# A change to a kernel

A Trainium2 kernel in raw Bass. Each change is traced through the code before it is run; then its result is given, and at the end why.

## The inputs

From the reference program:

~~~python
D_MODEL = 1024
BATCH = 1
SEQ = 1024
DEPTH = 1
HEAD_DIM = 64
D_MIX = D_MODEL
SSM_GROUP = 16
SSM_WIDTH = D_MIX // 4
SSM_GROUPS = SSM_WIDTH // SSM_GROUP
SSM_STATE = 64
DSA_HEADS = (D_MIX - SSM_WIDTH) // (2 * HEAD_DIM)
FOX_HEADS = DSA_HEADS
DSA_WIDTH = DSA_HEADS * HEAD_DIM
FOX_WIDTH = FOX_HEADS * HEAD_DIM
DSA_PATTERNS = ((128, 1), (512, 4), (2048, 16))
DSA_BLOCK = 128
FOX_BLOCK = 128
D_FF = ((8 * D_MODEL // 3 + 255) // 256) * 256
IN_SIZES = (SSM_WIDTH, 3 * DSA_WIDTH, 3 * FOX_WIDTH, FOX_HEADS)
N_IN = sum(IN_SIZES)
RMS_EPS = 1e-6
kernel_name = 'hybrid_s5_dilated_fox_block'
_drawn_inputs = setup_inputs
def setup_inputs(seed: int = 0) -> dict:
    key = jax.random.key(seed)
    ks = jax.random.split(key, 24)
    f32 = jnp.float32
    L, D, G, P, C = DEPTH, D_MODEL, SSM_GROUPS, SSM_STATE, SSM_GROUP
    def nrm(k, shape, scale):
        return jax.random.normal(k, shape, f32) * scale
    def gain(k, shape):
        return 1.0 + 0.02 * jax.random.normal(k, shape, f32)
    n_idx = jnp.arange(P, dtype=f32)
    return {
        'x': jax.random.normal(ks[0], (BATCH, SEQ, D), f32),
        'g_pre_mix': gain(ks[1], (L, D)),
        'w_in': nrm(ks[2], (L, D, N_IN), D ** -0.5),
        'b_f': 1.0 + 3.0 * jax.random.uniform(ks[3], (L, FOX_HEADS), f32),
        'ssm_log_dt': jax.random.uniform(ks[4], (L, G), f32, math.log(1e-3), math.log(1e-1)),
        'ssm_a_re': -0.5 + 0.01 * jax.random.normal(ks[5], (L, G, P), f32),
        'ssm_a_im': math.pi * n_idx + 0.01 * jax.random.normal(ks[6], (L, G, P), f32),
        'ssm_b_re': nrm(ks[7], (L, G, P, C), (2 * C) ** -0.5),
        'ssm_b_im': nrm(ks[8], (L, G, P, C), (2 * C) ** -0.5),
        'ssm_c_re': nrm(ks[9], (L, G, C, P), (2 * P) ** -0.5),
        'ssm_c_im': nrm(ks[10], (L, G, C, P), (2 * P) ** -0.5),
        'ssm_d': nrm(ks[11], (L, SSM_WIDTH), 1.0),
        'w_glu': nrm(ks[12], (L, SSM_WIDTH, SSM_WIDTH), SSM_WIDTH ** -0.5),
        'b_glu': nrm(ks[13], (L, SSM_WIDTH), 0.01),
        'g_mix': gain(ks[14], (L, D_MIX)),
        'w_out': nrm(ks[15], (L, D_MIX, D), D_MIX ** -0.5),
        'g_post_mix': gain(ks[16], (L, D)),
        'g_pre_ffn': gain(ks[17], (L, D)),
        'w_gate_up': nrm(ks[18], (L, D, 2 * D_FF), D ** -0.5),
        'w_down': nrm(ks[19], (L, D_FF, D), D_FF ** -0.5),
        'g_post_ffn': gain(ks[20], (L, D)),
    }
def setup_inputs(seed=0):
    import zlib
    import numpy as np
    out = dict(_drawn_inputs(seed))
    spreads = {}
    factors = {'ssm_a_re': 8.0,
     'ssm_b_re': 3.358,
     'ssm_b_im': 3.402,
     'ssm_c_re': 3.332,
     'ssm_c_im': 3.374,
     'b_glu': 8.0,
     'g_mix': 3.541,
     'g_post_mix': 3.493,
     'g_pre_ffn': 3.466,
     'g_post_ffn': 5.126}
    for name, (base, spread) in spreads.items():
        noise = np.random.default_rng([zlib.crc32(name.encode()), seed]).standard_normal(out[name].shape)
        drawn = base * np.exp(spread * noise) if base else spread * noise
        out[name] = __import__('jax').numpy.asarray(drawn.astype(out[name].dtype))
    for name, factor in factors.items():
        out[name] = (out[name] * factor).astype(out[name].dtype)
    return out
~~~

## The kernel

This version passes the check below. Parts that the changes do not touch are left out, as marked.

~~~python
import math
from contextlib import ExitStack
import numpy as np
import concourse.bass as bass
from concourse import mybir
P = 128
D = 1024
SEQ = 1024
KT = D // P
NT = SEQ // P
HALF = 512
DH = 64
# ... lines 13 to 15 left out
TS = 8
NC = SEQ // TS
NJ = G // 2
ATT_W = NH * DH
D_FF = 2816
FT = D_FF // P
PARTS = (8, 8, 6)
UF = SSM_W + NH
VW = 256
NV = 2 * ATT_W // VW
EPS = 1e-6
MASKED = -1e30
QB = 2
UNITS = NT // QB
ORDER = (3, 0, 2, 1)
PLACE = tuple(ORDER.index(g) for g in range(UNITS))
LNC_W = SEQ - P + QB * P
PCS = UNITS * (UNITS + 1) // 2
PR_W = QB * QB * P * PCS
C_QK = 0
C_OUT = C_QK + 4 * NH // 2
C_OUT2 = C_OUT + KT
C_FFN = C_OUT2 + KT
class NormSemaphores:
    def __init__(self, sem, name):
        self.sums = sem(name + "_sums")
        self.mean = sem(name + "_mean")
        self.seed = sem(name + "_seed")
        self.rstd = sem(name + "_rstd")
class SquareSemaphores:
    def __init__(self, sem, name):
        self.sq = sem(name + "_sq")
        self.added = sem(name + "_added")
def block_kernel(nc, x_t, gains, w_uf, w_v, w_stream, w_last, s_par, s_bc, rows, w_glu, b_f,
                 lnc_dram, out_t):
    f32, f32r, bf16 = mybir.dt.float32, mybir.dt.float32r, mybir.dt.bfloat16
    ALU, ACT, AX = mybir.AluOpType, mybir.ActivationFunctionType, mybir.AxisListType
    ctx = ExitStack()
    with ctx:
        qk_dram = nc.dram_tensor("qk_scratch", (2, 4, NH // 2, P, SEQ), f32, kind="Internal").ap()
        v_dram = nc.dram_tensor("v_scratch", (2 * NH, P, NT, DH), f32, kind="Internal").ap()
        cum_dram = nc.dram_tensor("cum_scratch", (NH, SEQ), f32, kind="Internal").ap()
        x2_dram = nc.dram_tensor("x2_scratch", (P, KT, SEQ), f32, kind="Internal").ap()
        qk_heads = qk_dram.rearrange("x a c (b d) n -> x a (c b) d n", b=2)
        def sem(name):
            return ctx.enter_context(nc.semaphore(name))
        def sem_list(name, n):
            return [sem(f"{name}{i}") for i in range(n)]
        par_in, bc_in, gains_in, bf_in, wg_in, row_in, lnc_in = (sem(n) for n in (
            "par_in", "bc_in", "gains_in", "bf_in", "wg_in", "row_in", "lnc_in"))
        ln_done = sem("ln_done")
        x_in, uf_in = sem_list("x_in", KT), sem_list("uf_in", KT // 2)
        ones_set, ident_set, ident2_set = sem("ones_set"), sem("ident_set"), sem("ident2_set")
        dve_chain, pool_chain, dve_waited = sem("dve_chain"), sem("pool_chain"), sem("dve_waited")
        w_loaded = sem_list("w_loaded", 2)
        w_high, w_split, mm_done, evacuated = (sem(n) for n in ("w_high", "w_split", "mm_done", "evacuated"))
        x_high, x_split, sq_x, sq_added, uf_high, uf_split, uf_mm, uf_copied, uf_scaled = (sem(n) for n in (
            "x_high", "x_split", "sq_x", "sq_added", "uf_high", "uf_split", "uf_mm", "uf_copied", "uf_scaled"))
        v_in, v_high_done, v_split, v_mm, v_scaled, v_out = (sem(n) for n in (
            "v_in", "v_high_done", "v_split", "v_mm", "v_scaled", "v_out"))
        f_mm, f_abs, f_exp, f_ln, f_cum, cum_out = (sem(n) for n in (
            "f_mm", "f_abs", "f_exp", "f_ln", "f_cum", "cum_out"))
        qk_high, qk_low, qk_out = sem("qk_high"), sem("qk_low"), sem_list("qk_out", 2)
        par_act, par_dve, powers, ut_mm, ut_out, mt_done, mb_mm, mb_out = (sem(n) for n in (
            "par_act", "par_dve", "powers", "ut_mm", "ut_out", "mt_done", "mb_mm", "mb_out"))
        d_done, e_done, kl_mm, kl_out, tz_zero, tz_in, x_mm, h_done, du_done, y_mm, y_sum = (sem(n) for n in (
            "d_done", "e_done", "kl_mm", "kl_out", "tz_zero", "tz_in", "x_mm", "h_done", "du_done", "y_mm", "y_sum"))
        gelu_done, gt_mm, gt_out, glu_mm, glu_sum, glu_sig, y_gated, y_ssm_sq = (sem(n) for n in (
            "gelu_done", "gt_mm", "gt_out", "glu_mm", "glu_sum", "glu_sig", "y_gated", "y_ssm_sq"))
        staged, values_in, fb_in = sem_list("staged", 2), sem_list("values_in", 2), sem("fb_in")
# ... lines 86 to 93 stand in the diff
            "zn", "x2_done", "h2_high", "h2_split", "x2_out", "x2_again"))
        silu_done, hf_done, hid_high, hid_low = (sem(n) for n in ("silu_done", "hf_done", "hid_high", "hid_low"))
        ze, out_done, out_done_pool, z_gained, out_stored = (sem(n) for n in (
            "ze", "out_done", "out_done_pool", "z_gained", "out_stored"))
        n1s_norm, n1_norm, nm_norm, no_norm, nf_norm, ne_norm = (NormSemaphores(sem, n) for n in (
            "n1s", "n1", "nm", "no", "nf", "ne"))
        zo_squares, h2_squares, ff_squares = (SquareSemaphores(sem, n) for n in ("zo", "h2", "ff"))
        def due(count):
            return not isinstance(count, int) or count > 0
        def sb(name, shape, dt=f32):
            return ctx.enter_context(nc.sbuf_tensor(name, shape, dt))
        def region(name, nbytes, *phases):
            out = {}
            for tensors in phases:
                with ExitStack() as phase:
                    for n, shape, dt in tensors:
                        out[n] = phase.enter_context(nc.sbuf_tensor(n, shape, dt))
            ctx.enter_context(nc.sbuf_tensor(name, [P, nbytes], mybir.dt.uint8))
            return out
        KB = 1024
        r1 = region("operand_region", 64 * KB,
                    [("op_hi", [P, KT, SEQ], f32r), ("op_lo", [P, KT, SEQ], f32r)],
                    [("sc", [P, QB, SEQ], f32), ("pr", [P, PR_W], f32), ("fb", [P, SEQ], f32),
                     ("ot", [P, 2, QB * P], f32), ("y_sq", [P, 2, NT, DH], f32),
                     ("y_sq_sum", [P, 2, NT, DH], f32)],
                    [("x2r", [P, KT, SEQ], f32), ("sq3", [P, 2, SEQ], f32), ("acc3", [P, SEQ], f32),
                     ("n3", [P, 2, SEQ], f32)])
        op_hi, op_lo = r1["op_hi"], r1["op_lo"]
        sc, pr, fb, ot, y_sq, y_sq_sum = (r1[n] for n in ("sc", "pr", "fb", "ot", "y_sq", "y_sq_sum"))
        r2 = region("hidden_region", 64 * KB,
                    [("ufh", [P, KT, UF], f32r), ("ufl", [P, KT, UF], f32r), ("uf_raw", [P, KT, UF], f32),
                     ("acc1", [P, SEQ], f32), ("vh", [P, 2, KT, VW], f32r), ("vl", [P, 2, KT, VW], f32r)],
                    [("dre", [P, NJ, TS + 1, CH], f32), ("dim", [P, NJ, TS + 1, CH], f32),
                     ("ere", [P, NJ, NC], f32), ("eim", [P, NJ, NC], f32), ("pt", [P, 2, NJ, (TS + 1) * CH], f32),
                     ("ut", [P, G, NC], f32),
                     ("tz", [P, G, P], f32), ("mt", [P, 2, NJ, P], f32), ("mb", [P, 2, NJ, P], f32),
                     ("wg", [P, 2, SSM_W], f32), ("row", [P, 2, SSM_W], f32)],
                    [("qa", [P, 2, SEQ], f32r), ("ql", [P, 2, SEQ], f32r), ("ks", [P, 2, SEQ], f32r),
                     ("vs", [P, 2, NT, P], f32r), ("pth", [P, 4, 2, QB * P], f32r),
                     ("ptl", [P, 4, 2, QB * P], f32r), ("vv", [P, 2, NT, DH], f32), ("lnc", [P, LNC_W], f32)],
                    [("x2", [P, KT, SEQ], f32), ("sq2", [P, 2, SEQ], f32), ("acc2", [P, SEQ], f32),
                     ("acc2b", [P, SEQ], f32), ("n2", [P, 2, SEQ], f32), ("sq2b", [P, 2, HALF], f32),
                     ("nf_rstd", [P, HALF], f32)],
                    [("hid_hi", [P, 8, SEQ], f32r), ("hid_lo", [P, 8, SEQ], f32r)])
        ufh, ufl, vh, vl, uf_raw, acc1 = (r2[n] for n in ("ufh", "ufl", "vh", "vl", "uf_raw", "acc1"))
        dre, dim_, ere, eim, ut, tz, mt, mb, pt, wg, row = (r2[n] for n in
            ("dre", "dim", "ere", "eim", "ut", "tz", "mt", "mb", "pt", "wg", "row"))
        qa, ql, ks, vs, pth, ptl, vv, lnc = (r2[n] for n in ("qa", "ql", "ks", "vs", "pth", "ptl", "vv", "lnc"))
        x2, sq2, acc2, acc2b, n2, sq2b, nf_rstd = (r2[n] for n in (
            "x2", "sq2", "acc2", "acc2b", "n2", "sq2b", "nf_rstd"))
        hid_hi, hid_lo = r2["hid_hi"], r2["hid_lo"]
        r3 = region("sum_region", 32 * KB,
                    [("xt", [P, KT, SEQ], f32)],
                    [("vst", [P, NV, NT, VW], f32)],
                    [("hs", [P, 2, NJ, NC], f32), ("qk_hi", [P, 2, SEQ], f32r), ("qko", [P, 2, SEQ], f32),
                     ("yn", [P, TS, SSM_W], f32)],
                    [("skip_lo", [P, 16 * KB], mybir.dt.uint8), ("qk_lo", [P, 2, SEQ], f32r)],
                    [("skip_fz", [P, 24 * KB], mybir.dt.uint8), ("fz", [NH, 2, SEQ], f32)],
                    [("ya", [P, NT, 2 * NH, DH], f32)],
                    [("z", [P, KT, SEQ], f32)])
        xt, vst, hs, qk_hi, qk_lo, qko, yn, fz, ya, z = (r3[n] for n in
            ("xt", "vst", "hs", "qk_hi", "qk_lo", "qko", "yn", "fz", "ya", "z"))
        r4 = region("chunk_region", 16 * KB,
                    [("w_hi", [P, 2, KT, P], f32r), ("w_lo", [P, 2, KT, P], f32r)],
                    [("sq1", [P, 2, SEQ], f32), ("n1", [P, 2, SEQ], f32)])
        w_hi, w_lo, sq1, n1 = (r4[n] for n in ("w_hi", "w_lo", "sq1", "n1"))
        w_raw = sb("w_raw", [P, 2, KT, P])
        r5 = region("small_region", 4 * TS * UF + 64,
                    [("ug", [P, G, TS, CH], f32), ("fl", [P, TS, NH], f32)],
                    [("tg", [P, SEQ], f32), ("hf", [P, SEQ], f32)])
# ... lines 164 to 167 left out
        ident2 = sb("ident2", [P, DH])
# ... lines 169 to 289 left out
        def _(sync):
# ... lines 291 to 305 left out
            for w in range(NV):
                sync.wait_ge(v_scaled, NT * (w + 1))
                for h in range(4):
                    sync.dma_start(v_dram[4 * w + h], vst[:, w, :, h * DH:(h + 1) * DH]).then_inc(v_out, 16)
# ... lines 310 to 346 left out
            sync.wait_ge(pv_done, 2 * NH * 10)
# ... lines 348 to 411 left out
        def y_bank(g, r):
            return ps[:, 6 + PLACE[g] % 2, QB * P + r * DH:QB * P + (r + 1) * DH]
        @block.scalar
        def _(act):
# ... lines 416 to 512 left out
            def exp_row(i, j, g, r):
# ... lines 514 to 516 left out
                if due(u - 3):
                    act.wait_ge(y_done, u - 3)
# ... lines 519 to 521 left out
            def pt_high(i, j, g, b):
                pc, slot = piece(i, j, g, b), slot_of(j, g, b)
                if due(pc - 3):
                    act.wait_ge(pv_done, pc - 3)
# ... lines 526 to 528 left out
            def ot_copy(i, j, g):
                if due(unit(i, j, g) - 1):
                    act.wait_ge(yt_mm, unit(i, j, g) - 1)
                act.wait_ge(pv_done, piece(i, j, g, g) + 1)
                act.activation(ot[:, PLACE[g] % 2, :], outputs_bank(g), ACT.Copy).then_inc(ot_done, 1)
# ... lines 534 to 640 left out
        def _(dve):
# ... lines 642 to 773 left out
            def evacuate_qk(c, m, j):
                if due(m * 32):
                    dve.wait_ge(qk_out[j], m * 32)
                for h in range(2):
                    dve.wait_ge(mm_done, c * 2 + (h + 1))
                    dve.scalar_tensor_tensor(out=qko[:, j, half(h)], in0=ps[:, 2 * j + h, :],
                                             scalar=DH ** -0.5 if j == 0 else 1.0, in1=rb[:, half(h)],
                                             op0=ALU.mult, op1=ALU.mult).then_inc(evacuated, 1)
            def qk_step(c, m, j, n):
                ahead(split_low, dve, c, m, j)
                evacuate_qk(c, m, j)
            ahead(split_low, dve, 0, 0, 0)
            dve.wait_ge(v_out, 16 * 4 * NV)
            dve.wait_ge(v_mm, NV * NT)
            tt(u1, a_re, b_re, ALU.mult)
            link(tt(u2, a_im, b_im, ALU.mult))
            link(tt(m_re, u1, u2, ALU.subtract))
            evacuate_qk(0, 0, 0)
            ahead(split_low, dve, 1, 0, 1)
            tt(u1, a_re, b_im, ALU.mult)
            link(tt(u2, a_im, b_re, ALU.mult))
            tt(m_im, u1, u2, ALU.add).then_inc(mt_done, 1)
            evacuate_qk(1, 0, 1)
            qk_step(2, 1, 0, 2)
            dve.wait_ge(f_ln, 1)
            link(dve.tensor_scalar(fz[:, 0, :], fz[:, 0, :], 0.0, None, ALU.min))
            link(tt(fz[:, 1, :], fz[:, 1, :], fz[:, 0, :], ALU.subtract))
            dve.tensor_tensor_scan(out=fz[:, 0, :], data0=ones[0:NH, 0:1].to_broadcast((NH, SEQ)), data1=fz[:, 1, :],
                                   initial=0.0, op0=ALU.mult, op1=ALU.add).then_inc(f_cum, 1)
            qk_step(3, 1, 1, 3)
            ahead(split_low, dve, 4, 2, 0)
            dve.wait_ge(x_mm, 1)
            dve.wait_ge(e_done, 1)
            x_re, x_im = (ps[:, 4 + 2 * r:6 + 2 * r, :].rearrange("p b (j c) -> p (b j) c", c=NC) for r in range(2))
            t1, t2 = (pt[:, r, :, 0:NC] for r in range(2))
            z_re, z_im = mt[:, 0], mt[:, 1]
            tt(t1, x_re, ere[:], ALU.mult)
            link(tt(t2, x_im, eim[:], ALU.mult))
            link(tt(z_re, t1, t2, ALU.add))
            tt(t1, x_im, ere[:], ALU.mult)
            link(tt(t2, x_re, eim[:], ALU.mult))
            link(tt(z_im, t1, t2, ALU.subtract))
            for r in range(2):
                for j in range(NJ):
                    ins = dve.tensor_tensor_scan(out=ss[:, r, j, :], data0=sp[:, RHO, j:j + 1].to_broadcast((P, NC)),
                                                 data1=mt[:, r, j, :], initial=0.0, op0=ALU.mult, op1=ALU.add)
            link(ins)
            evacuate_qk(4, 2, 0)
            ahead(split_low, dve, 5, 2, 1)
            dve.wait_ge(tz_in, 16 * TS)
            dve.memset(hs[:, :, :, 0:1], 0.0)
            cut = slice(0, NC - 1)
            cmul(hs[:, 0, :, 1:NC], hs[:, 1, :, 1:NC], ss[:, 0, :, cut], ss[:, 1, :, cut],
                 ere[:, :, cut], eim[:, :, cut], t1[:, :, cut], t2[:, :, cut])
            dve.tensor_copy(q(TC), q(T1)).then_inc(h_done, 1)
            evacuate_qk(5, 2, 1)
            steps(dve, 6, 8, qk_step)
            dve.wait_ge(y_mm, 1)
            dve.wait_ge(du_done, 1)
            for g in range(G):
                a, b = bank_of(g)
                y = ps[:, 4 + a, b * P:(b + 1) * P].rearrange("p (t o) -> p t o", t=TS)
                ins = tt(yn[:, :, g * CH:(g + 1) * CH], y, ug[:, g], ALU.add)
            ins.then_inc(y_sum, 1)
            steps(dve, 8, 10, qk_step, peel=2)
            dve.wait_ge(glu_mm, 1)
            tt(sg[:], ps[:, 4:8, :].rearrange("p b (t n) -> p (b t) n", t=2),
               row[:, 1:2, :].to_broadcast((P, TS, SSM_W)), ALU.add).then_inc(glu_sum, 1)
            dve.wait_ge(glu_sig, 1)
            tt(yn[:], yn[:], sg[:], ALU.mult).then_inc(y_gated, 1)
            qk_step(10, 5, 0, 10)
            dve.wait_ge(y_ssm_sq, 1)
            rsqrt_in(dve, nm_norm, ssy[:, 1, 0:NT], ssy[:, 0, 0:NT], SSM_W)
            ahead(split_low, dve, 11, 5, 1)
            rsqrt_out(dve, link, nm_norm, ssy[:, 2, 0:NT], ssy[:, 1, 0:NT], ssy[:, 3, 0:NT])
# ... lines 849 to 854 stand in the diff
                if due(hc * PCS - PCS):
                    dve.wait_ge(pv_done, hc * PCS - PCS)
                dve.wait_ge(values_in[j], i * 16 + 16)
                dve.tensor_copy(vs[:, j, :, 0:DH], vv[:, j, :, :]).then_inc(values_high_done, 1)
            def row_max(i, j, g, r):
                u, w = unit(i, j, g), (g + 1) * QB * P
                dve.wait_ge(qk_done, u * 2 + (r + 1))
                if due(u * 2 + (r - 1)):
                    dve.wait_ge(exp_done, u * 2 + (r - 1))
                if j == 0:
                    off = SEQ - P - P * (QB * g + r)
                    bias = lnc[:, off:off + w]
                else:
                    dve.wait_ge(fb_in, i * 16 + 16)
                    bias = fb[:, 0:w]
                dve.wait_ge(lnc_in, 16)
                dve.sem_inc(dve_waited, 1)
                scores = ps[:, 2 * r:2 * r + 2, :].rearrange("p b n -> p (b n)")
                dve.tensor_tensor_reduce(out=sc[:, r, 0:w], in0=scores[:, 0:w], in1=bias,
                                         scale=-1.0, scalar=3e38, op0=ALU.add, op1=ALU.min,
                                         accum_out=nm[:, g, r:r + 1]).then_inc(row_max_done, 1)
            def pt_low(i, j, g, b):
                pc, slot = piece(i, j, g, b), slot_of(j, g, b)
                dve.wait_ge(pt_high_done, pc + 1)
                tt(ptl[:, slot % 4, :, :], ps[:, 4 + slot % 2, :].rearrange("p (b n) -> p b n", b=2),
                   pth[:, slot % 4, :, :].bitcast(f32), ALU.subtract).then_inc(pt_low_done, 1)
            def sum_inverse(i, j, g):
                dve.wait_ge(exp_done, unit(i, j, g) * 2 + 2)
                dve.reciprocal(rden[:, PLACE[g] % 2, :], den[:, g, :]).then_inc(rden_done, 1)
            def y_unit(i, j, g):
                u = unit(i, j, g)
                dve.wait_ge(yt_mm, u + 1)
                dve.wait_ge(rden_done, u + 1)
                tt(ya[:, QB * g:QB * (g + 1), i + NH * j, :],
                   ps[:, 6 + PLACE[g] % 2, QB * P:QB * P + QB * DH].rearrange("p (r d) -> p r d", r=QB),
                   rden[:, PLACE[g] % 2, :].unsqueeze(2).to_broadcast((P, QB, DH)), ALU.mult).then_inc(y_done, 1)
            def dve_unit(i, j, g, ahead_, prev, on, last):
                if prev:
                    sum_inverse(*prev)
                for b in range(max(g + 1, 2)):
                    if b < QB and ahead_:
                        row_max(*ahead_, b)
                    if b < len(on) and on[b]:
                        pt_low(*on[b])
                    if b == 1 and prev:
                        y_unit(*prev)
                if g == ORDER[0] and not (last and j == 1):
                    values_high(*((i, 1) if j == 0 else (i + 1, 0)))
            values_high(0, 0)
            for g in ORDER[:2]:
                for r in range(QB):
                    row_max(0, 0, g, r)
            for n in range(2):
                pt_low(0, *PIECES[n])
            for j in range(2):
                dve.wait_ge(qk_out[j], 2 * 16 * NH)
            bodies(dve, dve_unit)
            sum_inverse(NH - 1, *BODY[-1])
            dve.wait_ge(y_att_sq, 2 * (2 * NH - 1))
            dve.tensor_reduce(ssy[:, 0, NT:2 * NT], y_sq_sum[:, 0], AX.X, ALU.add)
            y_unit(NH - 1, *BODY[-1])
            dve.wait_ge(y_done, 2 * NH * UNITS)
            last_y = ya[:, :, 2 * NH - 1, :]
            link(tt(y_sq[:, 1], last_y, last_y, ALU.mult))
            link(tt(y_sq_sum[:, 1], y_sq_sum[:, 1], y_sq[:, 1], ALU.add))
            link(dve.tensor_reduce(ssy[:, 0, 2 * NT:3 * NT], y_sq_sum[:, 1], AX.X, ALU.add))
            rsqrt_in(dve, nm_norm, ssy[:, 1, NT:3 * NT], ssy[:, 0, NT:3 * NT], ATT_W)
            def mix_low_part(n):
                k, h = MIX[n]
                dve.wait_ge(mix_high, n + 1)
# ... lines 925 to 1067 left out
        def _(pool):
# ... lines 1069 to 1079 left out
            for b in range(2):
                pool.affine_select(out=ident2[:], in_=ident2[:], compare_op=ALU.not_equal, fill=1.0, base=-DH * b,
                                   pattern=[[-1, DH]], channel_multiplier=1).then_inc(ident2_set, 1)
# ... lines 1083 to 1106 left out
            link(tt(dre[:].rearrange("p j l o -> p (j l o)"), pt[:, 0].rearrange("p j n -> p (j n)"),
                    pt[:, 1].rearrange("p j n -> p (j n)"), ALU.subtract))
            for l_ in range(TS + 1):
                pr_ = p_re[:, :, l_:l_ + 1].to_broadcast((P, NJ, CH))
                pi_ = p_im[:, :, l_:l_ + 1].to_broadcast((P, NJ, CH))
                tt(t1[:, :, l_], tb[:, 0], pi_, ALU.mult)
                tt(t2[:, :, l_], tb[:, 1], pr_, ALU.mult)
            link(pool.memset(eim[:, :, 0:1], 0.0))
            link(tt(dim_[:].rearrange("p j l o -> p (j l o)"), pt[:, 0].rearrange("p j n -> p (j n)"),
                    pt[:, 1].rearrange("p j n -> p (j n)"), ALU.add))
            pool.memset(pt[:, 0, 0:1, 0:1], 0.0).then_inc(d_done, 1)
            pool.wait_ge(d_done, 1)
            for b in range(7):
                n = 1 << b
                lo, hi = slice(0, n), slice(n, 2 * n)
                w_re, w_im = (wp[:, r, b, :].unsqueeze(2).to_broadcast((P, NJ, n)) for r in range(2))
                s1, s2 = (pt[:, r, :, 0:n] for r in range(2))
                s3, s4 = (pt[:, r, :, 64:64 + n] for r in range(2))
                tt(s1, ere[:, :, lo], w_re, ALU.mult)
                tt(s2, eim[:, :, lo], w_im, ALU.mult)
                tt(s3, ere[:, :, lo], w_im, ALU.mult)
                link(tt(s4, eim[:, :, lo], w_re, ALU.mult))
                tt(ere[:, :, hi], s1, s2, ALU.subtract)
                link(tt(eim[:, :, hi], s3, s4, ALU.add))
            pool.memset(pt[:, 0, 0:1, 0:1], 0.0).then_inc(e_done, 1)
            pool.wait_ge(v_mm, NV * NT)
            pool.dma_start(wg[:], w_glu).then_inc(wg_in, 16)
            pool.dma_start(row[:], rows.partition_broadcast(P)).then_inc(row_in, 16)
            pool.memset(tz[:], 0.0).then_inc(tz_zero, 1)
            pool.wait_ge(row_in, 16)
            pool.wait_ge(ut_out, 1)
            for t in range(TS):
                ins = tt(ug[:, :, t, :], ug[:, :, t, :], row[:, 0, :].rearrange("p (g c) -> p g c", c=CH), ALU.mult)
            ins.then_inc(du_done, 1)
            def qk_low_parts(c, j):
                pool.wait_ge(qk_high, c + 1)
                tt(qk_lo[:, j, :], qko[:, j, :], qk_hi[:, j, :].bitcast(f32), ALU.subtract).then_inc(qk_low, 1)
            for c in range(2):
                qk_low_parts(c, c % 2)
            pool.wait_ge(f_cum, 1)
            pool.dma_start(cum_dram, fz[:, 0, :]).then_inc(cum_out, 16)
            qk_low_parts(2, 0)
            pool.wait_ge(kl_out, 1)
            pool.wait_ge(tz_zero, 1)
            for s in range(TS):
                pool.dma_start(tz[CH * s:CH * (s + 1), :, CH * s:P], kl[0:CH, :, 0:P - CH * s]).then_inc(tz_in, 16)
            with pool.Fori(0, 3) as i:
                for j in range(2):
                    qk_low_parts(i * 2 + (3 + j), 1 - j)
            qk_low_parts(9, 1)
            def head_squares(i, j):
                hc = i * 2 + j
                pool.wait_ge(y_done, hc * UNITS + UNITS)
                if due(hc * 2):
                    pool.wait_ge(y_att_sq, hc * 2)
                pool.wait_ge(gains_in, 16)
                y = ya[:, :, i + NH * j, :]
                tt(y_sq[:, j], y, y, ALU.mult).then_inc(y_att_sq, 1)
                pool.wait_ge(y_att_sq, hc * 2 + 1)
                tt(y_sq_sum[:, j], y_sq_sum[:, j], y_sq[:, j], ALU.add).then_inc(y_att_sq, 1)
            def stage(i, j):
                hc = i * 2 + j
                if due(hc * NT - NT):
                    pool.wait_ge(qk_done, hc * NT - NT)
                for out, part, kind in ((qa[0:DH], 0, 0), (qa[DH:P], 0, 0), (ks[0:DH], 0, 1), (ks[DH:P], 1, 1),
                                        (ql[0:DH], 1, 0)):
                    pool.dma_start(out[:, j, :], qk_heads[part, 2 * j + kind, i]).then_inc(staged[j], 16)
            def values_low(i, j):
                pool.wait_ge(values_high_done, i * 2 + (j + 1))
                tt(vs[:, j, :, DH:P], vv[:, j, :, :], vs[:, j, :, 0:DH].bitcast(f32),
                   ALU.subtract).then_inc(values_low_done, 1)
            for j in range(2):
                pool.wait_ge(qk_out[j], 2 * 16 * 2)
            pool.wait_ge(y_ssm_sq, 1)
            for j in range(2):
                stage(0, j)
                qk_low_parts(10 + j, j)
            values_low(0, 0)
            pool.wait_ge(mm_done, 2 * C_OUT)
            link(pool.memset(y_sq_sum[:], 0.0))
            values_low(0, 1)
            for j in range(2):
                pool.wait_ge(qk_out[j], 2 * 16 * NH)
            stage(1, 0)
            with pool.Fori(1, NH - 1) as i:
                for j in range(2):
                    values_low(i, j)
                    head_squares(i - 1, j)
                    stage(*((i, 1) if j == 0 else (i + 1, 0)))
            values_low(NH - 1, 0)
            head_squares(NH - 2, 0)
            stage(NH - 1, 1)
            values_low(NH - 1, 1)
            head_squares(NH - 2, 1)
            head_squares(NH - 1, 0)
            def add_squares(squares, acc, sq, h, k):
                count = h * (KT - 1) + k
                pool.wait_ge(squares.sq, h * KT + k + 1)
                if count > 1:
                    pool.wait_ge(squares.added, count - 1)
                a = sq[:, 0, half(h)] if k == 1 else acc[:, half(h)]
                tt(acc[:, half(h)], a, sq[:, k % 2, half(h)], ALU.add).then_inc(squares.added, 1)
            def add_residual_squares(h, k):
                n = h * KT + k
                pool.wait_ge(h2_squares.sq, n + 1)
                if n:
                    pool.wait_ge(h2_squares.added, n)
                tt(acc2b[:, half(h)], acc2b[:, half(h)], sq2b[:, n % 2, :], ALU.add).then_inc(h2_squares.added, 1)
            for k in range(1, KT):
                add_squares(zo_squares, acc2, sq2, 0, k)
            link(pool.memset(acc2b[:], 0.0))
            for n in range(KT):
                if n >= 3:
                    add_residual_squares(0, n - 3)
                if n:
                    add_squares(zo_squares, acc2, sq2, 1, n)
            for k in range(KT - 3, KT):
                add_residual_squares(0, k)
            for k in range(KT):
                add_residual_squares(1, k)
            for p_, n in enumerate(PARTS):
                f0 = sum(PARTS[:p_])
                with pool.Fori(0, n) as i:
                    for h in range(2):
                        pool.wait_ge(hid_high, i * 2 + (2 * f0 + h + 1))
                        pool.wait_ge(x2_out, 16 * 2)
                        tt(hid_lo[:, i, half(h)], hf[:, half(h)], hid_hi[:, i, half(h)].bitcast(f32),
                           ALU.subtract).then_inc(hid_low, 1)
            for h in range(2):
                for k in range(1, KT):
                    add_squares(ff_squares, r1["acc3"], r1["sq3"], h, k)
            pool.wait_ge(ne_norm.rstd, 2)
            pool.wait_ge(x2_again, 16 * KT)
            for k in range(OUT_DVE, KT):
                pool.wait_ge(z_gained, k + 1 - OUT_DVE)
                link(tt(z[:, k, half(1)], z[:, k, half(1)], rb[:, half(1)], ALU.mult))
                tt(z[:, k, half(1)], z[:, k, half(1)], r1["x2r"][:, k, half(1)], ALU.add).then_inc(out_done_pool, 1)
        @block.tensor
        def _(pe):
            pe.wait_ge(x_high, 1)
            pe.wait_ge(uf_high, 1)
            for s in range(TS):
                pe.matmul(ps[:, s, 0:UF], op_hi_c[:, 0, s, :], ufh[:, 0, :], start=True, stop=False)
            for k in range(KT):
                pe.wait_ge(x_split, k + 1)
                pe.wait_ge(uf_split, k // 2 + 1)
                for s in range(TS):
                    out = ps[:, s, 0:UF]
# ... lines 1255 to 1295 left out
            for a in range(4):
                for b in range(4):
                    g = 4 * a + b
                    last = pe.transpose(ps[:, 4 + a, b * P:(b + 1) * P],
                                        ug[:, g, :, :].rearrange("p t c -> p (t c)"), ident[:])
                last.then_inc(ut_mm, 1)
            pe.wait_ge(n1_norm.mean, 1)
            pe.wait_ge(f_abs, 1)
            def qk_step(c, m, j, n):
                chunk_products(pe, c, j, op_hi, op_lo)
            steps(pe, 0, 4, qk_step, peel=4)
            pe.wait_ge(mt_done, 1)
            pe.wait_ge(ut_out, 1)
            for a in range(4):
                for b in range(4):
                    last = pe.transpose(ps[:, 4 + a, b * P:(b + 1) * P], mt[:, a // 2, 4 * (a % 2) + b, :], ident[:])
                last.then_inc(mb_mm, 1)
            pe.wait_ge(mb_out, 1)
            pe.wait_ge(d_done, 1)
            for a in range(4):
                for b in range(4):
                    g = group_at(a, b)
                    r, j = slice(ST * (g % 2), ST * (g % 2 + 1)), g // 2
                    out = ps[0:CH, 4 + a, b * P:(b + 1) * P]
                    pe.matmul(out, bbar[r, 0, j, :], dre[r, j, 0:TS, :], start=True, stop=False)
                    last = pe.matmul(out, bbar[r, 1, j, :], dim_[r, j, 0:TS, :], start=False, stop=True)
                last.then_inc(kl_mm, 1)
            pe.wait_ge(kl_out, 1)
            for r in range(2):
                for g in range(G):
                    j, rows_ = g // 2, slice(ST * (g % 2), ST * (g % 2 + 1))
                    last = pe.matmul(ps[rows_, 4 + 2 * r + j // 4, (j % 4) * NC:(j % 4 + 1) * NC],
                                     mb[:, r, j, rows_], ut[:, g, :], start=True, stop=True)
            last.then_inc(x_mm, 1)
            steps(pe, 4, 8, qk_step)
            pe.wait_ge(h_done, 1)
            pe.wait_ge(tz_in, 16 * TS)
            for g in range(G):
                j, r = g // 2, slice(ST * (g % 2), ST * (g % 2 + 1))
                a, b = bank_of(g)
                out = ps[:, 4 + a, b * P:(b + 1) * P]
                pe.matmul(out, ut[:, g, :], tz[:, g, :], start=True, stop=False)
                pe.matmul(out, hs[r, 0, j, :], dre[r, j, 1:TS + 1, :], start=False, stop=False)
                last = pe.matmul(out, hs[r, 1, j, :], dim_[r, j, 1:TS + 1, :], start=False, stop=True)
            last.then_inc(y_mm, 1)
            steps(pe, 8, 10, qk_step)
            pe.wait_ge(gelu_done, 1)
            for a in range(4):
                for b in range(4):
                    t, k = (4 * a + b) // 2, (4 * a + b) % 2
                    last = pe.transpose(ps[:, 4 + a, b * P:(b + 1) * P], yn[:, t, k * P:(k + 1) * P], ident[:])
                last.then_inc(gt_mm, 1)
            pe.wait_ge(gt_out, 1)
            pe.wait_ge(wg_in, 16)
            for t in range(TS):
                for k in range(2):
                    last = pe.matmul(ps[:, 4 + t // 2, (t % 2) * SSM_W:(t % 2 + 1) * SSM_W], gt[:, 2 * t + k, :],
                                     wg[:, k, :], start=k == 0, stop=k == 1)
            last.then_inc(glu_mm, 1)
            steps(pe, 10, 12, qk_step)
            pe.wait_ge(glu_sum, 1)
            pe.wait_ge(evacuated, 2 * C_OUT)
            def scores(i, j, g, r):
                u, w = unit(i, j, g), (g + 1) * QB * P
                if g == ORDER[0] and r == 0:
                    pe.wait_ge(staged[j], i * 80 + 80)
                if due(u * 2 + (r - 1)):
                    pe.wait_ge(row_max_done, u * 2 + (r - 1))
                qs = slice((QB * g + r) * P, (QB * g + r + 1) * P)
                for b in range(-(-w // HALF)):
                    n = min(HALF, w - b * HALF)
# ... lines 1367 to 1373 stand in the diff
                last.then_inc(qk_done, 1)
            def transposed(i, j, g, b):
                pc, slot = piece(i, j, g, b), slot_of(j, g, b)
                if b == 0:
                    pe.wait_ge(exp_done, unit(i, j, g) * 2 + 2)
                if due(pc - 1):
                    pe.wait_ge(pt_low_done, pc - 1)
                for a in range(2):
                    for r in range(QB):
                        last = pe.transpose(ps[:, 4 + slot % 2, (a * QB + r) * P:(a * QB + r + 1) * P],
                                            probs(g, r)[:, (2 * b + a) * P:(2 * b + a + 1) * P], ident[:])
                last.then_inc(pt_mm, 1)
            def outputs(i, j, g, b):
                slot = slot_of(j, g, b)
                if b == 0:
                    if due(unit(i, j, g) - 1):
                        pe.wait_ge(y_done, unit(i, j, g) - 1)
                    if g == ORDER[0]:
                        pe.wait_ge(values_low_done, i * 2 + (j + 1))
                pe.wait_ge(pt_low_done, piece(i, j, g, b) + 1)
                for a in range(2):
                    pe.matmul(outputs_bank(g), vs[:, j, 2 * b + a, :], pth[:, slot % 4, a, :],
                              start=b == 0 and a == 0, stop=False)
                    last = pe.matmul(outputs_bank(g), vs[:, j, 2 * b + a, :], ptl[:, slot % 4, a, :], start=False,
                                     stop=b == g and a == 1)
                last.then_inc(pv_done, 1)
            def y_back(i, j, g):
                pe.wait_ge(ot_done, unit(i, j, g) + 1)
                for r in range(QB):
                    last = pe.matmul(y_bank(g, r), ot[:, PLACE[g] % 2, r * P:(r + 1) * P], ident2[:], start=True, stop=True)
                last.then_inc(yt_mm, 1)
            def pe_unit(i, j, g, ahead_, prev, on, last):
                for b in range(max(g + 1, QB)):
                    if b < QB and ahead_:
                        scores(*ahead_, b)
                    if b <= g and on[b]:
                        transposed(*on[b])
                    if b <= g:
# ... lines 1412 to 1417 stand in the diff
            for n in range(2):
                transposed(0, *PIECES[n])
            bodies(pe, pe_unit)
            y_back(NH - 1, *BODY[-1])
            def mix_transposed(n):
                k, h = MIX[n]
                if due(n - 3):
                    pe.wait_ge(mix_split, n - 3)
                for a in range(4):
                    m = 4 * h + a
                    if k < SSM_W // P:
                        src = yn[:, m, k * P:(k + 1) * P]
                    else:
                        src = ya_flat[:, m, (k - 2) * P:(k - 1) * P]
                    last = pe.transpose(ps[:, 4 + n % 4, a * P:(a + 1) * P], src, ident[:])
                last.then_inc(mix_mm, 1)
            pe.wait_ge(y_scaled, 1)
            pe.wait_ge(y_done, 2 * NH * UNITS)
            for n in range(4):
                mix_transposed(n)
            pe.wait_ge(y_scaled, 2)
            pe.wait_ge(fox_scaled, 1)
            for n in range(4, MIX_FIRST):
                mix_transposed(n)
            pe.wait_ge(mix_split, MIX_FIRST)
            def rest_of_mix(k):
                if k == 1:
                    pe.wait_ge(y_scaled, 3)
                    pe.wait_ge(fox_scaled, 2)
                if k in range(1, 1 + len(MIX) - MIX_FIRST):
                    mix_transposed(MIX_FIRST + k - 1)
            half_products(pe, C_OUT, 0, 0, op_hi, op_lo, before=rest_of_mix)
            half_products(pe, C_OUT + 1, 1, 0, op_hi, op_lo)
            steps(pe, C_OUT + 2, C_OUT2, lambda c, m, j, n: half_products(pe, c, j, 0, op_hi, op_lo))
            pe.wait_ge(mix_split, len(MIX))
            def first_half_sums(k):
                if k == 6:
                    pe.wait_ge(zo_squares.added, KT - 1)
                    norm_sums(pe, no_norm, acc2, 4, 0)
            half_products(pe, C_OUT2, 0, 1, op_hi, op_lo, before=first_half_sums)
            half_products(pe, C_OUT2 + 1, 1, 1, op_hi, op_lo)
            steps(pe, C_OUT2 + 2, C_FFN, lambda c, m, j, n: half_products(pe, c, j, 1, op_hi, op_lo))
            def first_tile(j, h, before):
                c = C_FFN + j
                pe.wait_ge(w_split, c + 1)
                pe.wait_ge(evacuated, 2 * (c - 1))
                for k in range(KT):
                    before(k)
                    out = ps[:, 2 * j + h, :]
                    pe.matmul(out, w_hi[:, j, k, :], op_hi[:, k, half(h)], start=k == 0, stop=False)
                    pe.matmul(out, w_hi[:, j, k, :], op_lo[:, k, half(h)], start=False, stop=False)
                    last = pe.matmul(out, w_lo[:, j, k, :], op_hi[:, k, half(h)], start=False, stop=k == KT - 1)
                last.then_inc(mm_done, 1)
            def first_half_ready(k):
                pe.wait_ge(h2_split, k + 1)
                if k == 4:
                    pe.wait_ge(zo_squares.added, 2 * (KT - 1))
                    norm_sums(pe, no_norm, acc2, 4, 1)
                if k == 6:
                    pe.wait_ge(h2_squares.added, KT)
                    pe.matmul(ps[:, 6, :], ones[:], acc2b[:, half(0)], start=True, stop=True).then_inc(nf_norm.sums, 1)
            def last_half_sums(k):
                if k == 4:
                    pe.wait_ge(h2_squares.added, 2 * KT)
                    pe.matmul(ps[:, 7, :], ones[:], acc2b[:, half(1)], start=True, stop=True).then_inc(nf_norm.sums, 1)
            first_tile(0, 0, first_half_ready)
            first_tile(1, 0, lambda k: None)
            first_tile(0, 1, lambda k: pe.wait_ge(h2_split, KT + k + 1))
            first_tile(1, 1, last_half_sums)
            chunk_products(pe, C_FFN + 2, 0, op_hi, op_lo, late=1)
            chunk_products(pe, C_FFN + 3, 1, op_hi, op_lo)
# ... lines 1489 to 1576 left out
~~~

## The check

Each version is built for the chip and then run in the instruction-level simulator with its race detector on. The run must end, and the outputs must be finite and agree with the reference within bounds. A version can fail by a data race, a semaphore race, a deadlock, NaN or inf, wrong values, a read of memory that it has not written, or a refusal by the build. The simulator fills memory that was never written with NaN and refuses most reads of bytes that still belong to an earlier tile.

## Change 1, to the kernel above

~~~diff
--- before.py
+++ after.py
@@ -86,8 +86,8 @@
         values_high_done, values_low_done, qk_done, row_max_done, exp_done, pt_mm, pt_high_done, pt_low_done = (
             sem(n) for n in ("values_high_done", "values_low_done", "qk_done", "row_max_done", "exp_done", "pt_mm",
                              "pt_high_done", "pt_low_done"))
-        pv_done, ot_done, yt_mm, rden_done, y_done = (sem(n) for n in (
-            "pv_done", "ot_done", "yt_mm", "rden_done", "y_done"))
+        pv_done, ot_done, yt_mm, rden_done, y_done, ql_zeroed = (sem(n) for n in (
+            "pv_done", "ot_done", "yt_mm", "rden_done", "y_done", "ql_zeroed"))
         y_att_sq, y_scaled, fox_scaled, mix_mm, mix_high, mix_split = (sem(n) for n in (
             "y_att_sq", "y_scaled", "fox_scaled", "mix_mm", "mix_high", "mix_split"))
         zn, x2_done, h2_high, h2_split, x2_out, x2_again = (sem(n) for n in (
@@ -849,6 +849,7 @@
             dve.wait_ge(nm_norm.rstd, 1)
             tt(yn[:], yn[:], ssy[:, 2, 0:NT].unsqueeze(2).to_broadcast((P, TS, SSM_W)),
                ALU.mult).then_inc(y_scaled, 1)
+            dve.memset(ql[DH:P].bitcast(f32), 0.0).then_inc(ql_zeroed, 1)
             evacuate_qk(11, 5, 1)
             def values_high(i, j):
                 hc = i * 2 + j
@@ -1367,7 +1368,7 @@
                     out, key = ps[:, 2 * r + b, 0:n], slice(b * HALF, b * HALF + n)
                     masked = j == 1 and b == (w - 1) // HALF
                     pe.matmul(out, qa[:, j, qs], ks[:, j, key], start=True, stop=False)
-                    last = pe.matmul(out, ql[0:DH, j, qs], ks[0:DH, j, key], start=False, stop=not masked)
+                    last = pe.matmul(out, ql[:, j, qs], ks[:, j, key], start=False, stop=not masked)
                     if masked:
                         last = pe.matmul(ps[:, 2 * r + b, n - QB * P:n], ident_b[:], mask_b[:, r, :],
                                          start=False, stop=True)
@@ -1412,6 +1413,7 @@
                         outputs(i, j, g, b)
                     if b == min(g, 1) and prev:
                         y_back(*prev)
+            pe.wait_ge(ql_zeroed, 1)
             for g in ORDER[:2]:
                 for r in range(QB):
                     scores(0, 0, g, r)
~~~

### Trace

1. The hunks, in order.
 - Hunk 1 adds a semaphore, `ql_zeroed`.
 - Hunk 2 adds a DVE memset of `ql[DH:P].bitcast(f32)`: partitions 64–127, 2 × 1024 fp32 each, incrementing `ql_zeroed`.
 - Hunk 3 widens the second score matmul from `ql[0:DH]`, `ks[0:DH]` to all 128 partitions, with unchanged PSUM output.
 - Hunk 4 adds `pe.wait_ge(ql_zeroed, 1)` before the first `scores`.

2. Semaphore space. The printed names, with six norm objects of four and three square objects of two, come to 153. One more stays below the 256 hardware semaphores that the Trainium skill gives, of which some are reserved. No tensor is added, so SBUF is unchanged.

3. Which bytes does the memset overwrite? In `hidden_region` phase 3, `qa` is 2·1024·4 = 8192 B at 0–8192, and `ql` is at 8192–16384. In phase 2, `dre` is 8·9·16·4 = 4608 B at 0–4608, `dim` at 4608–9216, `ere` at 9216–13312 and `eim` at 13312–17408. The memset therefore lands on the tail of `dim`, all of `ere` and most of `eim`. In phase 1 it meets the end of `ufh` (8384 B, if UF = 262) and `ufl`.

4. Are those older readers finished?
 - PE's last printed read of `dim_` is the y matmul ending in `last.then_inc(y_mm, 1)`. DVE executes `dve.wait_ge(y_mm, 1)` well before the memset.
 - `ufh`/`ufl` matmuls come earlier on PE, whose matmuls complete in program order, so `y_mm` covers them too.
 - Pool's construction of `dim` ends in `d_done`, awaited by PE before the kl matmuls. Its `ere`/`eim` work ends in `e_done`, awaited by DVE.
 - DVE's own last reads of `ere`/`eim` are in `cmul`, before `h_done`. PE waits `h_done` before the y matmuls, and DVE later waits `y_mm`, so the chain returns to DVE.

 That closes the overwrite for the printed readers.

5. Does anything write these bytes afterwards? `stage` uses `(ql[0:DH], 1, 0)` for `ql`, so its DMA touches partitions 0–63 only. `qa` and `ks` have other byte ranges. The memset may run while `stage(0, 0)` is in flight, because both follow `y_ssm_sq`, but the partitions are disjoint. `pth` starts at 32768 and `vs` at 24576. `x2` of phase 4 does cover `ql`, but it belongs after attention; its first writer is left out, and the diff does not extend the lifetime past the score matmuls that already read `ql[0:DH]`. Zeros therefore survive all heads; one memset covers both `j` slots.

6. Could the wait hang PE? On DVE the memset precedes `evacuate_qk(11, 5, 1)`, and PE already has `pe.wait_ge(evacuated, 2 * C_OUT)` with C_OUT = 12, which includes that evacuation's two increments. The memset needs only what that evacuation needs in queue order. `ql_zeroed` goes 0 → 1 from one increment and is awaited at 1 once. There is no cycle and no ambiguous count.

7. Is the matmul arithmetic unchanged? `stage` puts q high into both halves of `qa`, k high into `ks[0:DH]`, k low into `ks[DH:P]`, and q low into `ql[0:DH]`. The first product gives qh·kh + qh·kl. The second becomes ql·kh + 0·kl. `ks[DH:P]` is written by the staged DMA from part 1, and is already read by the first matmul. PE waits `staged[j]` at `i * 80 + 80`: five DMAs of 16, both halves included. For i = 0 that is 80, for a middle i = 3 it is 320, for the last i = 5 it is 480. kl is finite, so the added term is zero.

8. Matmul shape: contraction 128 on both operands, M = 128, N ≤ 512. The output remains `ps[:, 2 * r + b, 0:n]` within one bank, with `start=False` and the same `stop`. No PSUM access is added. Rows now match the first matmul's.

9. Is the memset operand legal? It is SBUF, starts at partition 64, a quadrant boundary, at a 4-byte-aligned address, and both dtypes are four bytes wide. Zero has the same bits in fp32 and fp32r. Could the build object to an fp32r operand whose upper half was produced as fp32? Other printed producers write fp32r-typed destinations directly, so this write is new in kind. The Trainium skill does not say that a producer must write fp32r. This stays a residual uncertainty, without a printed line showing a refusal.

10. DVE neighbours: the scaling of `yn` before and `evacuate_qk` after use `yn`, `ssy`, `qko`, `ps` and `rb`, none of which is `ql`. No new read-after-write appears on DVE.

11. Weighing: the riskiest access is the full-height read of `ql`, whose upper half is zeroed once and ordered by `pe.wait_ge(ql_zeroed, 1)`; its overwrite of `dim` is ordered by `dve.wait_ge(y_mm, 1)`. The remaining risk is a builder rule on the bitcast producer. The forecast is a pass with unchanged scores.

Verdict before the run: it passes the check (chance of passing: 66 in 100).

### Result

The version passed the check. It also gave the right result on a Trainium2 chip.

## Why change 1 passed

A near version failed with a data race:

~~~text
RaceCondition: Serialization hazard (Pool instruction with Q7 core 4 writing SBUF partitions 64-79 then Pool instruction with Q7 core 0 writing SBUF partitions 64-79): the earlier instruction is Pool instruction #135 and engine Pool is only synchronized with Pool instructions through #134 when the current instruction issues; two Q7 cores both reading, or both writing, the same 16 SBUF partitions at the same time can corrupt data and hang the Pool engine (seen on trn2 hardware). Make the Pool engine wait for the earlier instruction's completion before it issues the current one.
Earlier instruction:
[cut]
~~~

From that version to this one:

~~~diff
--- before.py
+++ after.py
@@ -850,4 +850,5 @@
             tt(yn[:], yn[:], ssy[:, 2, 0:NT].unsqueeze(2).to_broadcast((P, TS, SSM_W)),
                ALU.mult).then_inc(y_scaled, 1)
+            dve.memset(ql[DH:P].bitcast(f32), 0.0).then_inc(ql_zeroed, 1)
             evacuate_qk(11, 5, 1)
             def values_high(i, j):
@@ -1179,5 +1180,4 @@
                 pool.wait_ge(qk_out[j], 2 * 16 * 2)
             pool.wait_ge(y_ssm_sq, 1)
-            pool.memset(ql[DH:P].bitcast(f32), 0.0).then_inc(ql_zeroed, 1)
             for j in range(2):
                 stage(0, j)
~~~

The change adds one memset and one full-height read of it. The easiest place to break was the engine that clears `ql[DH:P]`. The operand starts at partition 64, so on Pool its Q7 core 0 serves partitions 64–79. A Pool instruction over all 128 partitions from start 0 uses core 4 there.

The near version issued that memset as `pool.memset(ql[DH:P].bitcast(f32), 0.0)`, and the message reports core 4 and then core 0 both writing partitions 64–79, with Pool synchronized only through #134 and not #135. The pair is likely a full-height `tt(qk_lo[:, j, :], ...)` and that memset: the printed waits between them, `qk_out[j]` at 64 and `y_ssm_sq`, do not name `qk_low`. The deciding rule comes from the message; the Trainium skill's GPSIMD page agrees that consecutive Pool instructions are no barrier between cores.

Here `dve.memset(...)` removes that Pool instruction. On DVE, earlier users of the bytes (`dim`, `ere`, `eim`) are finished through `dve.wait_ge(y_mm, 1)`, `stage` writes only `ql[0:DH]`, and `pe.wait_ge(ql_zeroed, 1)` orders the read. The value is unchanged, since 0·kl is added. The near version was not run on a chip.

The trace in hindsight. Steps 3 to 7 decided it: the memset's bytes, their older readers, the later DMA, the wait and the zero term. Recounted: `ql` at 8192–16384, `ere` at 9216–13312, `C_OUT` = 12, and `staged` at 80, 320 and 480 for i = 0, 3 and 5 all agree with the code. 

Step 9 left open whether the build accepts this fp32 memset feeding an fp32r operand; the build accepted it, and the chip gave the right result. Step 5 rested partly on left-out lines for the first writer of `x2`. The trace did not weigh why the memset stands on DVE rather than Pool, which is where the near version failed.

To carry over. When a clear of an upper partition range such as `ql[DH:P]` is added, check its engine: on Pool, an operand starting at 64 maps cores to partitions differently from a full-height neighbour, and if that neighbour writes the same partitions, the clear needs a wait for its completion or an explicit drain.
